# A change to a kernel

A Trainium2 kernel in raw Bass. Each change is traced through the code before it is run; then its result is given, and at the end why.

## The inputs

From the reference program:

~~~python
D_MODEL = 1024
BATCH = 1
SEQ = 256
DEPTH = 1
D_MIX = D_MODEL
ATTN_HEAD_DIM = 64
ATTN_HEADS = (D_MIX // 2) // ATTN_HEAD_DIM
ATTN_KV_HEADS = 2
ATTN_WIDTH = ATTN_HEADS * ATTN_HEAD_DIM
ATTN_KV_WIDTH = ATTN_KV_HEADS * ATTN_HEAD_DIM
WINDOW = 128
BLOCK = 128
ROPE_THETA = 10000.0
GLA_HEADS = 4
GLA_WIDTH = D_MIX - ATTN_WIDTH
GLA_DV = GLA_WIDTH // GLA_HEADS
GLA_DK = GLA_DV // 2
GLA_QK_WIDTH = GLA_HEADS * GLA_DK
GLA_GATE_RANK = 16
GLA_GATE_TAU = 16.0
GLA_CHUNK = 64
D_FF = 2816
PLE_DIM = 256
EPS = 1e-6
IN_SIZES = (ATTN_WIDTH, ATTN_KV_WIDTH, ATTN_KV_WIDTH,
            GLA_QK_WIDTH, GLA_QK_WIDTH, GLA_WIDTH, GLA_GATE_RANK, GLA_WIDTH)
D_IN = sum(IN_SIZES)
DEPTH_2 = 2
N_AB_LAYERS = (DEPTH_2 + 1) // 2
N_C_LAYERS = DEPTH_2 // 2
M_HEADS = 4
M_QK_DIM = 64
M_V_DIM = 128
M_CHUNK = 64
GATE_SOFTCAP = 15.0
G_HEADS = 4
G_K_DIM = 128
G_V_DIM = 128
G_CHUNK = 64
SHORT_CONV = 4
C_HEADS = 8
C_K_DIM = D_MODEL // C_HEADS
C_V_DIM = D_MODEL // C_HEADS
C_CHUNK = 32
def setup_inputs(seed=0):
    out = dict(first_inputs(seed))
    for name, value in second_inputs(seed + 1).items():
        if name != "x":
            out[name + "_2"] = value
    return out
def setup_inputs(seed=0):
    import zlib
    import numpy as np
    out = dict(_drawn_inputs(seed))
    spreads = {}
    factors = {'q_norm': 6.104,
     'k_norm': 5.215,
     'attn_sinks': 31.34,
     'ple_gate_norm': 3.801,
     'ffn_conv_b_2': 2.739}
    for name, (base, spread) in spreads.items():
        noise = np.random.default_rng([zlib.crc32(name.encode()), seed]).standard_normal(out[name].shape)
        drawn = base * np.exp(spread * noise) if base else spread * noise
        out[name] = __import__('jax').numpy.asarray(drawn.astype(out[name].dtype))
    for name, factor in factors.items():
        out[name] = (out[name] * factor).astype(out[name].dtype)
    return out
~~~

## The kernel

This version passes the check below. Parts that the changes do not touch are left out, as marked.

~~~python
from contextlib import ExitStack
import numpy as np
import concourse.bass as bass
from concourse import mybir
F32 = mybir.dt.float32
F32R = mybir.dt.float32r
U32 = mybir.dt.uint32
ALU = mybir.AluOpType
ACT = mybir.ActivationFunctionType
AX_X = mybir.AxisListType.X
P = 128
SEQ = 256
NT = SEQ // P
D = 1024
KC = D // P
# ... lines 16 to 19 left out
BANK = 512
RING = 6
# ... lines 22 to 49 left out
class Steps:
# ... lines 51 to 53 left out
    def sem(self, name):
        if name not in self.sems:
            self.sems[name] = self.ctx.enter_context(self.nc.semaphore(name))
        return self.sems[name]
    def did(self, engine, name):
        assert name not in self.made, name
        self.count[engine] = self.count.get(engine, 0) + 1
        self.made[name] = (f"{engine}_done", self.count[engine])
        return self.sem(f"{engine}_done"), 1
    def after(self, name):
        if self.numbered is None:
            return self.sem("pe_done"), 1
        s, n = self.numbered[name]
        return self.sem(s), n
def build(nc, A, out, numbered, stop=None):
    const_at, _ = shape_constants()
    ctx = ExitStack()
    with ctx:
        steps = Steps(nc, ctx, numbered)
        after = steps.after
        def sb(name, shape, dt=F32):
            return ctx.enter_context(nc.sbuf_tensor(name, shape, dt))
        def sem(name):
            return ctx.enter_context(nc.semaphore(name))
# ... lines 78 to 80 left out
        xh = sb("xh", [P, KC, SEQ], F32R)
        xl = sb("xl", [P, KC, SEQ], F32R)
# ... lines 83 to 86 left out
        const = sb("const", [P, A["const"].shape[1]])
# ... lines 88 to 90 left out
        psum = ctx.enter_context(nc.psum_tensor("psum", [P, 8, BANK], F32))
# ... lines 92 to 100 left out
        def bank(b, a=0, n=BANK):
            return psum[:, b, a:a + n]
# ... lines 103 to 107 left out
        cg = arena[:, 2048:4096].rearrange("p (a g c t) -> p a g c t", a=2, g=2, c=2)
        nrm = arena[:, 11776:13824].rearrange("p (t d) -> p t d", t=NT)
        emb = arena[:, 0:2048].rearrange("p (t d) -> p t d", t=NT)
        sgm = arena[:, 2048:4096].rearrange("p (t d) -> p t d", t=NT)
        taps = sb("taps", [P, 2, 4, 2 * FC])
        p_hi, p_lo = sb("p_hi", [P, 2, SEQ], F32R), sb("p_lo", [P, 2, SEQ], F32R)
        rope = arena[:, 11168:11680].rearrange("p (a b n) -> p a b n", a=2, b=2)
        loaded = [sem(f"loaded{n}") for n in range(RING)]
        hi_done = sem("hi_done")
        lo_done = sem("lo_done")
        used = sem("used")
        sg_ready = sem("sg_ready")
        hp_ready = sem("hp_ready")
        hid_turn = sem("hid_turn")
        hid_hi = sem("hid_hi")
        hid_lo = sem("hid_lo")
        conv_mid = sem("conv_mid")
        conv_one = sem("conv_one")
        conv_all = sem("conv_all")
# ... lines 127 to 132 stand in the diff
        out_sem = sem("stored")
        ng = A["norm_gains_2"]
        GAINS = [("ffn0", [A["ffn1_norm"][0]], "first_gain"), ("mix0", [A["mix_norm"][0]], "mix0.n11"),
                 ("ffn1", [A["ffn2_norm"][0]], "ffn1.n11"), ("emb", [A["ple_norm"][0]], "emb.e1"),
                 ("ple", [A["ple_gate_norm"][0]], "ple.n11"),
                 ("ab", [ng[0, 0]], "ab.n11"), ("abh", [A["ab_m_norm_2"][0], A["ab_g_norm_2"][0]], "ab.last"),
                 ("abp", [ng[0, 1]], "abo.p11"),
                 ("ffn2", [ng[0, 2]], "ffn2.n11"), ("ffn2p", [ng[0, 3]], "ffn2.p11"),
                 ("hg", [ng[1, 0]], "hg.n11"), ("hgh", [A["c_norm_2"][0]], "hg.last"), ("hgp", [ng[1, 1]], "hgo.p11"),
                 ("ffn3", [ng[1, 2]], "ffn3.n11"), ("ffn3p", [ng[1, 3]], "ffn3.p11")]
        gain_at, counts = {}, [0, 0]
        for n, (name, parts, last_use) in enumerate(GAINS):
            counts[n % 2] += 16 * len(parts) if n else 0
            gain_at[name] = (n, counts[n % 2])
        def pool_gain(pool, name):
            n, _ = gain_at[name]
            if n >= 2:
                pool.wait_ge(*after(GAINS[n - 2][2]))
# ... lines 151 to 162 left out
        SWIGLU = [(A["ffn1_w_gate"][0], A["ffn1_w_up"][0], A["ffn1_w_down"][0]),
                  (A["ffn2_w_gate"][0], A["ffn2_w_up"][0], A["ffn2_w_down"][0])]
        CONVFF = [(A["ffn_w_up_2"][l][:, 0:F], A["ffn_w_up_2"][l][:, F:2 * F], A["ffn_w_down_2"][l]) for l in range(2)]
        FFN = SWIGLU + CONVFF
# ... lines 167 to 169 left out
            total_slots += slots
        def sp_slot(sp, s, i, shape, parts):
            if not (isinstance(i, int) and s + RING * i < RING):
                sp.wait_ge(lo_done, 2 * (s - RING) + 2 + 2 * RING * i)
            a, b = shape
            view = raw[:, s % RING, 0:a * b].rearrange("p (a b) -> p a b", a=a)
            for where, src in parts:
                dst = view[where] if isinstance(where, tuple) else view[:, where, :]
                sp.dma_start(dst, src).then_inc(loaded[s % RING], 16)
        def sp_gate_up(sp, s, i, n, g, halves=(0, 1)):
            wg, wu, _ = FFN[n]
            for k in halves:
                sp_slot(sp, s + k, i, (4, 512), [
                    ((slice(None), slice(None), slice(256 * j, 256 * j + 256)),
                     w.rearrange("(k p) n -> p k n", p=P)[:, 4 * k:4 * k + 4, bass.ds(g * GROUP, GROUP)])
                    for j, w in enumerate((wg, wu))])
        def sp_down(sp, s, i, n, g):
            wd = FFN[n][2].rearrange("(f p) n -> p f n", p=P)
# ... lines 188 to 201 stand in the diff
                sp_gate_up(sp, s - 2, 0, n, 0)
            else:
                sp_first_slot(sp)
                sp_gate_up(sp, 0, 0, 0, 0, halves=(1,))
            def body(i):
                for half in range(2):
                    sp_gate_up(sp, s + 3 * half, i, n, i * 2 + half + 1)
                    sp_down(sp, s + 3 * half + 2, i, n, i * 2 + half)
            ffn_loop(sp, body)
            s += 3 * (GROUPS - 3)
            for m in (0, 1):
                sp_gate_up(sp, s + 2 * m, 0, n, GROUPS - 2 + m)
            for m in range(3):
                sp_down(sp, s + 4 + m, 0, n, GROUPS - 3 + m)
        def ffn_loop(eng, body):
            body(0)
            with eng.Fori(1, GROUPS // 2 - 1) as i:
                body(i)
# ... lines 220 to 223 left out
        def split_hi(act, p, shape=(4, 512), i=0):
            if p == 0:
                act.wait_ge(first_half_in, 32)
            elif p % 2 == 0 or p == 1:
                act.wait_ge(loaded[(p // 2) % RING], 32 * (p // 2 // RING + 1) + 32 * i)
            if not (isinstance(i, int) and p + 2 * RING * i < RING):
                act.wait_ge(used, p - RING + 1 + 2 * RING * i)
            r, hi, _ = piece_of(p, shape)
            nc.scalar.activation(hi, r, ACT.Copy).then_inc(hi_done, 1)
        def split_lo(dve, p, shape=(4, 512), i=0):
            dve.wait_ge(hi_done, p + 1 + 2 * RING * i)
            r, hi, lo = piece_of(p, shape)
            nc.vector.tensor_tensor(lo, r, hi.bitcast(F32), ALU.subtract).then_inc(lo_done, 1)
        def gate_piece(p):
            r, _, _ = piece_of(p, (8, 16))
            both = whi[:, p % RING, 0:128].rearrange("p (k h n) -> p k h n", k=4, h=2)
            return r.rearrange("p (k n) -> p k n", k=4), both[:, :, 0, :], both[:, :, 1, :]
        def split_gate_hi(act, p, m):
            if m == 0:
                act.wait_ge(loaded[(p // 2) % RING], 32 * (p // 2 // RING + 1))
            act.wait_ge(used, p - RING + 1)
            r, hi, _ = gate_piece(p)
            nc.scalar.activation(hi, r, ACT.Copy).then_inc(hi_done, 1)
        def split_gate_lo(dve, p, m):
            dve.wait_ge(hi_done, p + 1)
            r, hi, lo = gate_piece(p)
            nc.vector.tensor_tensor(lo, r, hi.bitcast(F32), ALU.subtract).then_inc(lo_done, 1)
        def weights(p, a, b):
            return (whi[:, p % RING, 0:a * b].rearrange("p (a b) -> p a b", a=a),
                    wlo[:, p % RING, 0:a * b].rearrange("p (a b) -> p a b", a=a))
        def three(pe_out, sh, sl, mh, ml, start, stop):
            nc.tensor.matmul(pe_out, sh, mh, start=start, stop=False, skip_group_check=True)
            nc.tensor.matmul(pe_out, sh, ml, start=False, stop=False, skip_group_check=True)
            return nc.tensor.matmul(pe_out, sl, mh, start=False, stop=stop, skip_group_check=True)
        def pe_turn(pe, X, t, b, to, tile, ready):
            pe.wait_ge(*after(ready))
            for c in range(4):
                last = nc.tensor.transpose(bank(to, c * P, P), tile[:, t, b * BANK + c * P:b * BANK + c * P + P], ident)
            last.then_inc(*steps.did("pe", f"{X}.T{t}{b}"))
        def turned(t, b, at):
            return (bank(at).rearrange("p (c t) -> p c t", c=4),
                    xh[:, 4 * b:4 * b + 4, t * P:t * P + P], xl[:, 4 * b:4 * b + 4, t * P:t * P + P])
        def act_turn(act, X, t, b, at):
            src, hi, _ = turned(t, b, at)
            act.wait_ge(*after(f"{X}.T{t}{b}"))
            nc.scalar.activation(hi, src, ACT.Copy).then_inc(*steps.did("act", f"{X}.xh{t}{b}"))
        def dve_turn(dve, X, t, b, at):
            src, hi, lo = turned(t, b, at)
            dve.wait_ge(*after(f"{X}.xh{t}{b}"))
            nc.vector.tensor_tensor(lo, src, hi.bitcast(F32), ALU.subtract).then_inc(*steps.did("dve", f"{X}.xl{t}{b}"))
        half_power = few.take(64)
        first_gain_rows = arena[0:KC, 8192:8192 + P]
        first_gain = few.take(KC)
        opening_dump = arena[:, 6144:8192].rearrange("p (t d) -> p t d", t=NT)
        def act_rstds(act, name, r, total, count):
            nc.scalar.activation(r, total, ACT.Ln, scale=1.0 / count, bias=eps_col).then_inc(*steps.did("act", f"{name}.log"))
            act.wait_ge(*after(f"{name}.log"))
            nc.scalar.activation(r, r, ACT.Exp, scale=-0.5).then_inc(*steps.did("act", name))
# ... lines 282 to 296 left out
        def turn_bank(X, t, b):
            return (4 if X == "hg" else 0) + 2 * t + b
# ... lines 299 to 303 left out
        def cut(tile, t, b):
            return tile[:, t, b * BANK:b * BANK + BANK]
# ... lines 306 to 309 left out
        def act_squares(act, src, total, t, b, done, dump=None):
            nc.scalar.activation(cut(nrm, t, b) if dump is None else dump, src, ACT.Square, scale=float(D) ** -0.5, accum_out=total[:, 2 * t + b:2 * t + b + 1])\
                .then_inc(*steps.did("act", done))
        def act_between(act, prev, X):
# ... lines 314 to 323 left out
            def gate(t, b):
                act.wait_ge(*product_ready(prev, t, b))
                nc.scalar.activation(cut(sgm, t, b), bank(2 * t + b), ACT.Sigmoid).then_inc(*steps.did("act", f"ple.g{t}{b}"))
            def squares(t, b):
                wait_h(act, prev, t, b)
                act_squares(act, cut(h, t, b), row_sums(X)[0], t, b, f"{X}.ss{t}{b}",
                            cut(opening_dump, t, b) if X in SCALED_LATE else None)
                if b == 0 and prev != "ple":
                    act_first_half(act, X, "ss", t)
            def turn(t, b):
                act_turn(act, X, t, b, turn_bank(X, t, b))
# ... lines 335 to 359 left out
            elif X in TILE_FIRST:
# ... lines 361 to 369 left out
                first_pieces(split_hi, act, X, (2,))
                if X == "ple":
                    squares(1, 0)
                turn(0, 0)
                if X == "mix0":
                    squares(1, 0)
                turn(0, 1)
                if prev == "ple":
                    gate(1, 1)
                    first_pieces(split_hi, act, X, (3,))
                if X == "ple":
                    squares(1, 1)
                    act_rstd(act, X, "ss", 1)
                    first_pieces(split_hi, act, X, (3,))
# ... lines 384 to 387 left out
                if prev == "ple":
                    squares(1, 0)
                else:
                    first_pieces(split_hi, act, X, (3,))
                squares(1, 1)
# ... lines 393 to 395 left out
            elif X in SCALED_LATE:
                squares(0, 0)
                turn(0, 0)
                squares(0, 1)
                turn(0, 1)
                squares(1, 0)
                first_pieces(split_hi, act, X, (2,))
                squares(1, 1)
                first_pieces(split_hi, act, X, (3,))
                turn(1, 0)
                turn(1, 1)
                for t in range(NT):
                    act_rstd(act, X, "ss", t)
                return
            else:
                squares(0, 0)
                squares(0, 1)
                act_rstd(act, X, "ss", 0)
                squares(1, 0)
                turn(0, 0)
                turn(0, 1)
                squares(1, 1)
                act_rstd(act, X, "ss", 1)
            if X:
                if X in ROWS_FIRST and not post:
                    first_pieces(split_hi, act, X, (2, 3))
                turn(1, 0)
                turn(1, 1)
        def wait_h(eng, prev, t, b):
# ... lines 425 to 485 stand in the diff
            def turn(t, b):
# ... lines 487 to 511 stand in the diff
            nc.scalar.activation(r[:, t:t + 1], total[:, 2 * t:2 * t + 1], ACT.Identity, bias=eps_col)\
                .then_inc(*steps.did("act", f"{part}.{ss}m{t}"))
        def act_rstd(act, part, ss, t):
            total, r = row_sums(part)
            m = r[:, t:t + 1]
            act.wait_ge(*after(f"{part}.{ss}{t}1"))
            act.wait_ge(*after(f"{part}.{ss}m{t}"))
            nc.scalar.activation(m, total[:, 2 * t + 1:2 * t + 2], ACT.Ln, bias=m).then_inc(*steps.did("act", f"{part}.{ss}n{t}"))
            act.wait_ge(*after(f"{part}.{ss}n{t}"))
            nc.scalar.activation(m, m, ACT.Exp, scale=-0.5).then_inc(*steps.did("act", f"{part}.{ss}r{t}"))
        def pool_between(pool, prev, X):
            if prev != "ple":
                return
            total, r = row_sums(X)
            for t in range(NT):
                m = r[:, t:t + 1]
                pool.wait_ge(*after(f"{X}.ss{t}0"))
                nc.gpsimd.tensor_scalar(m, total[:, 2 * t:2 * t + 1], EPS, None, ALU.add).then_inc(*steps.did("pool", f"{X}.ssm{t}"))
# ... lines 530 to 534 left out
        def dve_between(dve, prev, X):
            post = prev in POST
            def product_gain(t, b):
# ... lines 538 to 542 left out
                nc.vector.tensor_tensor(cut(nrm, t, b), bank(2 * t + b), g[:, b * BANK:b * BANK + BANK], ALU.mult)\
                    .then_inc(*steps.did("dve", f"{prev}.p{t}{b}"))
            def gated(t, b):
                dve.wait_ge(*after(f"ple.g{t}{b}"))
                nc.vector.tensor_tensor(cut(sgm, t, b), cut(sgm, t, b), cut(emb, t, b), ALU.mult).then_inc(*steps.did("dve", f"ple.m{t}{b}"))
            def add(t, b):
                hh = cut(h, t, b)
# ... lines 550 to 552 left out
                elif post:
                    dve.wait_ge(*after(f"{prev}.psr{t}"))
                    dve.wait_ge(*after(f"{prev}.p{t}{b}"))
                    last = nc.vector.scalar_tensor_tensor(hh, cut(nrm, t, b), row_sums(prev)[1][:, t:t + 1], hh, ALU.mult, ALU.add)
                else:
# ... lines 558 to 560 left out
                    last = nc.vector.tensor_tensor(hh, hh, cut(sgm, t, b), ALU.add)
                last.then_inc(*steps.did("dve", f"{prev}.h{t}{b}"))
            def normed(t, b):
                g = gain_of(dve, X)[:, b * BANK:b * BANK + BANK]
                if X in SCALED_LATE:
                    dve.wait_ge(*after(f"{prev}.h{t}{b}"))
                    nc.vector.tensor_tensor(cut(nrm, t, b), cut(h, t, b), g, ALU.mult).then_inc(*steps.did("dve", f"{X}.n{t}{b}"))
                    return
                dve.wait_ge(*after(f"{X}.ssr{t}"))
                nc.vector.scalar_tensor_tensor(cut(nrm, t, b), cut(h, t, b), row_sums(X)[1][:, t:t + 1],
                                               g, ALU.mult, ALU.mult)\
                    .then_inc(*steps.did("dve", f"{X}.n{t}{b}"))
            def turn(t, b):
                dve_turn(dve, X, t, b, turn_bank(X, t, b))
# ... lines 575 to 680 left out
        def pe_idle_products(pe, n, to):
            for _ in range(n):
                nc.tensor.matmul(bank(to), zero_r[:, :], hidh[:, 0, :, :], start=True, stop=True, skip_group_check=True)
        def pe_between(pe, X, piece=None):
# ... lines 685 to 690 left out
            if X == "ple":
                pe_turn_second(pe, X)
                pe.wait_ge(*after("ple.xl01"))
# ... lines 694 to 699 left out
            if piece and X not in ROWS_FIRST:
                pe.wait_ge(*after(f"{X}.xl00"))
                piece(0, 0)
                piece(0, 1)
                pe.wait_ge(*after(f"{X}.xl01"))
                piece(0, 2)
            if X in ROWS_FIRST:
                pe_idle_products(pe, IDLE_TURN[X], 6 if X == "hg" else 4)
                pe.wait_ge(*after(f"{X}.xl00"))
                piece(0, 0)
                piece(0, 1)
                if prev in POST:
                    pe.wait_ge(*after(f"{X}.xl01"))
# ... lines 713 to 723 left out
                pe.wait_ge(*after(f"{X}.xl01"))
# ... lines 725 to 754 left out
        def pe_piece(pe, p, hi, lo, start, i=0, tile=None):
            pe.wait_ge(lo_done, p + 1 + 2 * RING * i)
            wh, wl = weights(p, 1, D)
# ... lines 758 to 761 left out
            if tile != 0:
                last.then_inc(used, 1)
        def pe_last_pieces(pe, X, p, parts, split=(), ready={}, turned=False):
# ... lines 765 to 774 left out
            for at, (t, b, n) in enumerate(order):
                if turned and at in (0, 2 * len(parts)):
                    pe.wait_ge(*after(f"{X}.xl{t}1"))
                if n not in waited:
# ... lines 779 to 781 left out
                    pe.wait_ge(lo_done, p + n + 1)
                if (t, b, n) == (1, 1, early):
                    pe_turn_first(pe, following)
                hi, lo = parts[n]
                tok, col = slice(t * P, t * P + P), slice(b * BANK, b * BANK + BANK)
                wh, wl = weights(p + n, 1, D)
                last = three(bank(2 * t + b), hi[:, tok], lo[:, tok], wh[:, 0, col], wl[:, 0, col],
                             start=False, stop=(n == len(parts) - 1))
                if (t, b) == (1, 1):
                    last.then_inc(used, 1)
# ... lines 792 to 799 left out
        def pe_unit(pe, p, rows=(), columns=(), shape=(4, 512), which=(0, 1, 2, 3), tile=None, done=None):
            for k in which:
                pe.wait_ge(lo_done, p + k + 1)
                wh, wl = weights(p + k, shape[0] // 2, shape[1])
# ... lines 804 to 814 left out
                if done and k == which[-1]:
                    last.then_inc(*steps.did("pe", done))
                elif not done and tile != 0:
                    last.then_inc(used, 1)
# ... lines 819 to 827 left out
        def pe_rows_piece(pe, n, t, k):
# ... lines 829 to 831 left out
            pe.wait_ge(lo_done, p + 1)
            wh, wl = weights(p, 2, 512)
# ... lines 834 to 837 left out
            if t == 1:
                last.then_inc(used, 1)
            elif k == 3 and n >= 2:
                last.then_inc(*steps.did("pe", f"{X}.row0"))
        def act_first_row(act, n):
            act.wait_ge(*after(f"ffn{n}.row0"))
            nc.scalar.activation(first_rows[:, 0, :], bank(0), ACT.Copy).then_inc(*steps.did("act", f"ffn{n}.copied0"))
        def dve_first_row(dve, n):
            dve.wait_ge(used, 2 * first_slot[f"ffn{n}"] + 4)
# ... lines 847 to 855 left out
        def pe_gate_up(pe, n, g, q, p, i, after_piece={}):
            if not isinstance(g, int) or n * GROUPS + g >= 2:
                pe.wait_ge(hid_lo, g + n * GROUPS - 1)
            for k in range(4):
                if isinstance(g, int) and g == 0 and k % 2 == 0:
                    wait_turned(pe, f"ffn{n}", k // 2)
                pe.wait_ge(lo_done, p + k + 1 + 2 * RING * i)
                wh, wl = weights(p + k, 2, 512)
# ... lines 864 to 877 left out
                last.then_inc(used, 1)
# ... lines 879 to 922 left out
        def act_hidden(act, n, g, q, p, i, last_piece=None):
# ... lines 924 to 927 left out
            else:
                act.wait_ge(used, p + 2 * RING * i - (0 if first else 2))
# ... lines 930 to 952 left out
        def dve_hidden(dve, n, g, q, i):
# ... lines 954 to 966 left out
            for j in range(2):
                count = 2 * g + 2 * (G0 - 2 * GROUPS) + j + 1
                dve.wait_ge(conv_mid, count)
                for k, done in ((1, conv_one), (0, conv_all)):
# ... lines 971 to 978 left out
                    last.then_inc(done, 1)
# ... lines 980 to 982 left out
        def act_hid_hi(act, n, g, q, p, i):
# ... lines 984 to 987 left out
            if not (isinstance(g, int) and g < 2):
                act.wait_ge(used, p - 6 + 2 * RING * i)
            nc.scalar.activation(hidh[:, q], hidden_columns(q) if n < 2 else hp[:, q], ACT.Copy).then_inc(hid_hi, 1)
# ... lines 991 to 1069 left out
        def first_pieces(split, eng, st, which):
            for k in which if st in stages else ():
                if st in ("ple", "ab"):
                    if st == "ple":
                        split(eng, 2 * first_slot["emb"] + k, (2, D))
                    elif k < 4:
                        split(eng, 2 * first_slot["ab"] + k, (4, 512))
                    else:
                        (split_gate_hi if split is split_hi else split_gate_lo)(eng, 2 * first_slot["ab"] + k, k - 4)
                else:
                    split(eng, 2 * first_slot[st] + k)
# ... lines 1081 to 1136 left out
        def pe_g_k(pe, which):
# ... lines 1138 to 1140 left out
            for k in which:
                pe.wait_ge(lo_done, p + k + 1)
                wh, wl, rank = rank_weights(p + k)
                for kk in range(2):
# ... lines 1145 to 1149 left out
                    nc.tensor.matmul(psum[0:32, 6, 0:256], rank[:, kk, :], xh[:, kc, :], start=(kc == 0), stop=False,
                                     skip_group_check=True)
                    last = nc.tensor.matmul(psum[0:32, 6, 0:256], rank[:, kk, :], xl[:, kc, :], start=False,
                                            stop=(kc == KC - 1), skip_group_check=True)
                last.then_inc(used, 1)
        def rank_weights(p):
            hi = whi[:, p % RING, 0:576].rearrange("p (k n) -> p k n", k=2)
# ... lines 1157 to 1162 left out
        def split_rank_hi(act, p):
            if p % 2 == 0:
                act.wait_ge(loaded[(p // 2) % RING], 32 * (p // 2 // RING + 1))
            act.wait_ge(used, p - RING + 1)
            hi = whi[:, p % RING, 0:576].rearrange("p (k n) -> p k n", k=2)[:, :, 0:272]
            nc.scalar.activation(hi, rank_raw(p), ACT.Copy).then_inc(hi_done, 1)
        def split_rank_lo(dve, p):
            dve.wait_ge(hi_done, p + 1)
            r, (wh, wl, rank) = rank_raw(p), rank_weights(p)
            nc.vector.tensor_tensor(rank[:, :, 16:32], r[:, :, 256:272], rank[:, :, 0:16].bitcast(F32), ALU.subtract)
            nc.vector.tensor_tensor(wl, r[:, :, 0:256], wh.bitcast(F32), ALU.subtract).then_inc(lo_done, 1)
# ... lines 1174 to 1176 left out
        A_PARTS = {"q": (8, slice(0, 8), psum[:, 0:2, :], qn, qr, arena[:, 6784:7808], "a.sq"),
                   "k": (2, slice(8, 10), psum[:, 2:4, 0:128], kn, kr, tmp[:, 0:256], "a.v")}
        def pool_rope(pool):
            pool.wait_ge(params, PARAMS)
            for n, g in enumerate(("q_norm", "k_norm")):
                c, s_ = (rope[:, n, m, :].rearrange("p (t d) -> p t d", t=NT) for m in range(2))
                lo, hi = slice(0, 32), slice(32, 64)
# ... lines 1184 to 1188 left out
        def act_a_q_squares(act):
            act.wait_ge(used, piece_at("mix0", 1))
            nc.scalar.activation(sq_rows[:, :, 0:512], psum[:, 0:2, :], ACT.Square).then_inc(*steps.did("act", "a.sq"))
        def act_a_k_squares(act):
            act.wait_ge(*after("a.kv"))
            nc.scalar.activation(sq_rows[:, :, 512:640], psum[:, 2:4, 0:128], ACT.Square).then_inc(*steps.did("act", "a.sk"))
            nc.scalar.activation(av, psum[:, 2:4, 128:256], ACT.Copy).then_inc(*steps.did("act", "a.v"))
# ... lines 1196 to 1205 left out
        def dve_a_rope(dve, name):
            heads, _, src, n, o, t_, ready = A_PARTS[name]
# ... lines 1208 to 1211 left out
            lo, hi = slice(0, 32), slice(32, 64)
# ... lines 1213 to 1215 left out
            nc.vector.tensor_tensor(t_[:, :, :, lo], src[:, :, :, hi], over(s_[:, :, lo]), ALU.mult).then_inc(*steps.did("dve", f"a.{name}l"))
            nc.vector.tensor_tensor(t_[:, :, :, hi], src[:, :, :, lo], over(s_[:, :, hi]), ALU.mult).then_inc(*steps.did("dve", f"a.{name}h"))
            dve.wait_ge(*after(f"a.{name}h"))
            nc.vector.tensor_tensor(o, n, t_, ALU.add).then_inc(*steps.did("dve", f"a.{name}o"))
        def dve_a_scale(dve, name):
            heads, at, _, _, o, _, _ = A_PARTS[name]
# ... lines 1222 to 1231 left out
        def pe_a_turn(pe):
# ... lines 1233 to 1241 left out
            last.then_inc(*steps.did("pe", "a.T"))
        def act_a_turned(act):
            act.wait_ge(*after("a.T"))
            nc.scalar.activation(rows(qT), psum[:, 0:2, :], ACT.Copy).then_inc(*steps.did("act", "a.qT"))
        def dve_a_turned(dve):
            dve.wait_ge(*after("a.T"))
# ... lines 1248 to 1264 left out
        def dve_a_softmax(dve, tiles):
            sink = spread["attn_sinks"].rearrange("p (i q) -> p q i", q=2)
            for t, (scores, mask, banks, width) in enumerate(((s0, cst("own"), [[0], [1]], P),
# ... lines 1268 to 1286 left out
                nc.vector.tensor_tensor(by_head(a_exs), sink, by_head(a_max), ALU.subtract).then_inc(*steps.did("dve", f"a.sm{t}"))
# ... lines 1288 to 1336 left out
        def dve_a_out(dve):
            dve.wait_ge(*after("a.O"))
            for t in range(NT):
                heads = lambda a: a.rearrange("p (i q d) -> p q i d", q=2, d=64)
                nc.vector.tensor_tensor(heads(mix[:, t, 0:512]), heads(bank(t)),
                                        a_den[:, 8 * t:8 * t + 8].rearrange("p (q i) -> p q i", q=2).unsqueeze(3)
                                        .broadcast_to([P, 2, 4, 64]), ALU.mult).then_inc(*steps.did("dve", f"a.mix{t}"))
# ... lines 1344 to 1356 left out
        def act_g_q(act):
            act.wait_ge(used, piece_at("mix0", 2))
            nc.scalar.activation(gq, bank(4), ACT.Copy, scale=0.125).then_inc(*steps.did("act", "g.q"))
        def dve_g_k(dve):
            dve.wait_ge(used, piece_at("mix0", 3))
# ... lines 1362 to 1366 left out
        def act_g_v(act):
            act.wait_ge(used, piece_at("mix0", 4))
            act.wait_ge(*after("a.T"))
            for t, b in ((0, 3), (1, 7)):
                nc.scalar.activation(gv[:, t, :], bank(b), ACT.Copy).then_inc(*steps.did("act", f"g.v{t}"))
# ... lines 1372 to 1374 left out
        def pe_g_alpha(pe):
            pe.wait_ge(*after("g.rT"))
            for c in range(2):
                last = nc.tensor.matmul(bank(6, c * 256, 256), gate_up[:, c * P:c * P + P], glrT, start=(c == 0), stop=True,
                                        skip_group_check=True)
# ... lines 1380 to 1385 left out
        def act_g_alpha(act):
# ... lines 1387 to 1389 left out
            nc.scalar.activation(lt, lt, ACT.Exp, scale=-1.0).then_inc(*steps.did("act", "g.exp"))
            act.wait_ge(*after("g.exp"))
            nc.scalar.activation(lt, lt, ACT.Ln, bias=1.0).then_inc(*steps.did("act", "g.ln"))
        def dve_g_log(dve):
            dve.wait_ge(*after("g.ln"))
            nc.vector.scalar_tensor_tensor(la, la, 0.0, lt, ALU.min, ALU.subtract).then_inc(*steps.did("dve", "g.la"))
# ... lines 1396 to 1414 left out
        def dve_level_l(dve, X, n, half, q, k, e, l, ready=()):
# ... lines 1416 to 1427 left out
        ALL_LEVELS = [P] + LEVELS
# ... lines 1429 to 1453 left out
        def pe_g_levels(pe):
            for s in range(1, len(G_ORDER)):
# ... lines 1456 to 1459 left out
                if s in (3, 4, 5, 6):
                    k, t = divmod(s - 3, 2)
                    pe.wait_ge(*after(f"mix0o.xl{t}0"))
                    pe_out(pe, "mix0o", k, tile=t)
            pe_out(pe, "mix0o", 2, tile=0)
        def dve_g_put(dve, s):
# ... lines 1466 to 1478 left out
            half = ALL_LEVELS[n]
# ... lines 1480 to 1510 left out
        def act_g_gate(act):
            act.wait_ge(used, piece_at("mix0o", 0))
# ... lines 1513 to 1670 left out
        def pe_turn_p(pe):
# ... lines 1672 to 1675 left out
            last.then_inc(*steps.did("pe", "emb.T"))
        def act_turn_p(act):
            act.wait_ge(*after("emb.T"))
            nc.scalar.activation(p_hi[:, :, :], bank(6).rearrange("p (c t) -> p c t", c=2), ACT.Copy).then_inc(*steps.did("act", "emb.xh"))
        def dve_turn_p(dve):
            dve.wait_ge(*after("emb.xh"))
            nc.vector.tensor_tensor(p_lo[:, :, :], bank(6).rearrange("p (c t) -> p c t", c=2), p_hi[:, :, :].bitcast(F32), ALU.subtract)\
                .then_inc(*steps.did("dve", "emb.xl"))
        def pe_ple(pe):
            pe.wait_ge(*after("emb.xl"))
            p = 2 * first_slot["emb"]
            for c in range(2):
                pe.wait_ge(lo_done, p + c + 1)
                wh, wl = weights(p + c, 1, D)
# ... lines 1690 to 1693 left out
                last.then_inc(used, 1)
# ... lines 1695 to 1698 left out
        def act_ple(act):
            total = emb_sums[0]
            act.wait_ge(used, 2 * first_slot["ple"])
# ... lines 1702 to 1713 left out
        def dve_ple(dve):
            _, r = emb_sums
# ... lines 1716 to 1762 left out
        def act_conv_first(act, name):
            act.wait_ge(used, ab_p[name] + 4)
            b = conv_banks(name)
            for c in range(4):
                last = nc.scalar.activation(Y[name][:, c * 256:c * 256 + 256], bank(b[c // 2], (c % 2) * 256, 256), ACT.Identity,
                                            scale=conv_tap(name, 3, c))
# ... lines 1769 to 1782 left out
        def pe_ab_first(pe):
            def piece(t, k):
                pe_unit(pe, ab_p["mv"], rows=[(0, 512, [bank(0), bank(1)], (True, True))], which=(k,), tile=t)
            pe_between(pe, "ab", piece)
            for m in range(2):
                pe.wait_ge(lo_done, ab_p["small"] + m + 1)
                for kk in range(4):
# ... lines 1790 to 1792 left out
                    last = nc.tensor.matmul(psum[0:32, 7, 0:256], both, xl[:, kc, :], start=False, stop=(kc == KC - 1),
                                            skip_group_check=True)
                last.then_inc(used, 1)
# ... lines 1796 to 1801 left out
            last.then_inc(*steps.did("pe", "gate.T"))
            pe_unit(pe, ab_p["mqk"], columns=columns, which=(1, 2, 3))
        gate_cols = arena[0:32, 4096:4352]
        def act_gate_cols(act):
            act.wait_ge(used, ab_p["small"] + 2)
            nc.scalar.activation(gate_cols, psum[0:32, 7, 0:256], ACT.Copy).then_inc(*steps.did("act", "gate.cols"))
        def dve_gates(dve):
            dve.wait_ge(*after("gate.T"))
# ... lines 1810 to 1815 left out
        def act_gates(act):
            act.wait_ge(*after("gate.b"))
            nc.scalar.activation(by_t(gth), by_t(gz)[:, :, 0:8], ACT.Tanh, scale=1.0 / 15.0).then_inc(*steps.did("act", "gate.th"))
# ... lines 1819 to 1822 left out
            nc.scalar.activation(e[:, :, 4:8], e[:, :, 4:8], ACT.Exp, scale=-1.0).then_inc(*steps.did("act", "gate.ea"))
            nc.scalar.activation(e[:, :, 0:4], by_t(gcap)[:, :, 4:8], ACT.Exp, scale=-1.0).then_inc(*steps.did("act", "gate.ef"))
            nc.scalar.activation(e[:, :, 8:12], by_t(gz)[:, :, 12:16], ACT.Exp, scale=-1.0).then_inc(*steps.did("act", "gate.eb"))
# ... lines 1826 to 1832 left out
        def dve_gate_logs(dve):
# ... lines 1834 to 1836 left out
            nc.vector.scalar_tensor_tensor(l[:, :, 4:8], by_t(gz)[:, :, 8:12], 0.0, e[:, :, 4:8], ALU.max, ALU.add)\
                .then_inc(*steps.did("dve", "gate.sp"))
            dve.wait_ge(*after("gate.sp"))
# ... lines 1840 to 1876 left out
        def dve_delta_exponents(dve):
# ... lines 1878 to 1884 left out
            nc.vector.tensor_tensor(glast, glast, c[:, 0, 4:8], ALU.subtract).then_inc(*steps.did("dve", "dlast"))
# ... lines 1886 to 1904 left out
        def dve_m_v(dve):
            dve.wait_ge(used, ab_p["mv"] + 4)
# ... lines 1907 to 1978 left out
        def dve_row_scale(dve, name, dst, r, ready, done):
# ... lines 1980 to 1982 left out
            nc.vector.tensor_tensor(heads4(dst), psum[:, b:b + 2, :].rearrange("p t (k d) -> p t k d", k=4), spread_heads(r), ALU.mult)\
                .then_inc(*steps.did("dve", done))
# ... lines 1985 to 2060 left out
        def act_delta_start(act):
            act.wait_ge(*after("dN.T"))
            src = psum[:, 0:2, :].rearrange("p t (k n) -> p (t k) n", k=4)
            top, low = halves
# ... lines 2065 to 2073 left out
        def pe_delta_level(pe, n, part):
            top, low = halves
# ... lines 2076 to 2123 left out
        def dve_delta_level(dve, n, between=lambda: None):
            four = lambda a: a.rearrange("p (k n) -> p k n", k=4)
            half = lambda a, t: a[:, t * 512:t * 512 + 512]
            twice = lambda a, t: half(a, t).rearrange("p (k j n) -> p k j n", k=4, j=2)
            both = lambda a: four(a).unsqueeze(2).broadcast_to([P, 4, 2, HALF])
            top, low = halves
# ... lines 2130 to 2516 left out
        def dve_h_put(dve, g):
# ... lines 2518 to 2528 left out
            half = ALL_LEVELS[n] if n < len(ALL_LEVELS) else 0
# ... lines 2530 to 2778 left out
        def _(sp):
# ... lines 2780 to 2794 left out
        def _(pool):
# ... lines 2796 to 2830 left out
        def _(act):
# ... lines 2832 to 2847 left out
        def _(dve):
# ... lines 2849 to 2866 left out
        def _(pe):
# ... lines 2868 to 2880 left out
def kernel(**inputs):
# ... lines 2882 to 2887 left out
    def program(numbered):
        nc = _bacc.Bacc("TRN2", target_bir_lowering=False, num_devices=1)
        A = {name[3:]: nc.dram_tensor(name, a.shape, _mybir.dt.from_np(a.dtype), kind="ExternalInput").ap()
# ... lines 2891 to 2893 left out
    _, numbering = program(None)
    nc, _ = program(numbering)
    r = _run(nc, [arrays], core_ids=[0])
    return r.results[0]["out_0"]
~~~

## The check

Each version is built for the chip and then run in the instruction-level simulator with its race detector on. The run must end, and the outputs must be finite and agree with the reference within bounds. A version can fail by a data race, a semaphore race, a deadlock, NaN or inf, wrong values, a read of memory that it has not written, or a refusal by the build. The simulator fills memory that was never written with NaN and refuses most reads of bytes that still belong to an earlier tile.

## Change 1, to the kernel above

~~~diff
--- before.py
+++ after.py
@@ -127,6 +127,7 @@
         params = sem("params")
         p_in = sem("p_in")
         x_in = [sem(f"x_in{t}") for t in range(NT)]
+        x_half_in = [sem(f"x_half_in{t}") for t in range(NT)]
         gains_in = [sem(f"gain_in{n}") for n in range(2)]
         first_gain_in = sem("first_gain_in")
         first_half_in = sem("first_half_in")
@@ -188,14 +189,18 @@
             sp_slot(sp, s, i, (2, D), [(slice(c, c + 1), wd[:, bass.ds(g * 2 + c, 1), :]) for c in range(2)])
         def sp_first_slot(sp):
             view = raw[:, 0, :].rearrange("p (k n) -> p k n", k=4)
-            sp_x(sp, 0)
-            for k, done in ((0, first_half_in), (2, loaded[0])):
+            def half(k, done):
                 for j, w in enumerate(FFN[0][0:2]):
                     sp.dma_start(view[:, k:k + 2, 256 * j:256 * j + 256],
                                  w.rearrange("(k p) n -> p k n", p=P)[:, k:k + 2, 0:GROUP]).then_inc(done, 16)
-            sp_x(sp, 1)
-        def sp_x(sp, t):
-            sp.dma_start(h[:, t, :], A["x"][0, t * P:t * P + P, :]).then_inc(x_in[t], 16)
+            sp_x(sp, 0, 0, x_half_in[0])
+            half(0, first_half_in)
+            sp_x(sp, 1, 0, x_half_in[1])
+            half(2, loaded[0])
+            sp_x(sp, 0, 1, x_in[0])
+            sp_x(sp, 1, 1, x_in[1])
+        def sp_x(sp, t, b, done):
+            sp.dma_start(cut(h, t, b), A["x"][0, t * P:t * P + P, b * BANK:b * BANK + BANK]).then_inc(done, 16)
         def sp_ffn(sp, n):
             s = first_slot[f"ffn{n}"] + 2
             if n:
@@ -425,61 +430,62 @@
             eng.wait_ge(*after(f"{prev}.h{t}{b}"))
         def act_opening(act):
             X = "ffn0"
-            def high(t, b):
-                act.wait_ge(*after(f"{X}.n{t}{b}"))
-                _, hi, _ = turned(t, b, 0)
-                nc.scalar.activation(hi, first_columns(t, b), ACT.Copy).then_inc(*steps.did("act", f"{X}.xh{t}{b}"))
+            def high(t):
+                act.wait_ge(*after(f"{X}.T{t}1"))
+                act.wait_ge(*after("first_gain"))
+                turns, hi, _ = turned(t, 1, turn_bank(X, t, 1))
+                for c in range(4):
+                    nc.scalar.activation(hi[:, c], turns[:, c], ACT.Identity, scale=first_gain[:, 4 + c:5 + c])\
+                        .then_inc(*steps.did("act", f"{X}.xh{t}1{c}"))
             def squares(t, b):
-                if b == 0:
-                    act.wait_ge(x_in[t], 16)
+                act.wait_ge((x_half_in, x_in)[b][t], 16)
                 act_squares(act, cut(h, t, b), row_sums(X)[0], t, b, f"{X}.ss{t}{b}", cut(opening_dump, t, b))
-            high(0, 0)
             first_pieces(split_hi, act, X, (0, 1))
-            high(0, 1)
-            squares(0, 0)
-            first_pieces(split_hi, act, X, (2,))
-            squares(0, 1)
-            high(1, 0)
-            high(1, 1)
-            first_pieces(split_hi, act, X, (3,))
-            squares(1, 0)
-            squares(1, 1)
+            high(0)
+            high(1)
+            first_pieces(split_hi, act, X, (2, 3))
+            for t in range(NT):
+                squares(t, 0)
+                squares(t, 1)
             for t in range(NT):
                 act_first_half(act, X, "ss", t)
                 act_rstd(act, X, "ss", t)
-        def first_columns(t, b):
-            return cut(nrm, t, b).rearrange("p (c t) -> p c t", c=4)
         def dve_opening(dve):
             X = "ffn0"
-            def scaled(t, b):
-                dve.wait_ge(*after(f"{X}.T{t}{b}"))
-                nc.vector.tensor_tensor(first_columns(t, b), bank(turn_bank(X, t, b)).rearrange("p (c t) -> p c t", c=4),
-                                        first_gain[:, 4 * b:4 * b + 4].unsqueeze(2).broadcast_to([P, 4, P]), ALU.mult)\
-                    .then_inc(*steps.did("dve", f"{X}.n{t}{b}"))
-            def low(t, b):
-                dve.wait_ge(*after(f"{X}.xh{t}{b}"))
-                _, hi, lo = turned(t, b, 0)
-                nc.vector.tensor_tensor(lo, first_columns(t, b), hi.bitcast(F32), ALU.subtract)\
-                    .then_inc(*steps.did("dve", f"{X}.xl{t}{b}"))
+            def high(t):
+                dve.wait_ge(*after(f"{X}.T{t}0"))
+                turns, hi, _ = turned(t, 0, turn_bank(X, t, 0))
+                nc.vector.tensor_tensor(hi, turns, first_gain[:, 0:4].unsqueeze(2).broadcast_to([P, 4, P]), ALU.mult)\
+                    .then_inc(*steps.did("dve", f"{X}.xh{t}0"))
+                dve.wait_ge(*after(f"{X}.xh{t}0"))
+            def low(t, b, chunks):
+                turns, hi, lo = turned(t, b, turn_bank(X, t, b))
+                if b == 1:
+                    dve.wait_ge(*after(f"{X}.xh{t}13"))
+                for c in chunks:
+                    g = first_gain[:, 4 * b + c:4 * b + c + 1]
+                    nc.vector.scalar_tensor_tensor(lo[:, c], turns[:, c], g, hi[:, c].bitcast(F32), ALU.mult, ALU.subtract)\
+                        .then_inc(*steps.did("dve", f"{X}.xl{t}{b}{c}"))
             dve.wait_ge(*after("first_gain.T"))
             nc.vector.tensor_copy(first_gain, bank(6, 0, KC)).then_inc(*steps.did("dve", "first_gain"))
             dve.wait_ge(*after("first_gain"))
-            scaled(0, 0)
-            scaled(0, 1)
-            low(0, 0)
-            first_pieces(split_lo, dve, X, (0, 1))
-            low(0, 1)
-            scaled(1, 0)
-            scaled(1, 1)
-            low(1, 0)
+            high(0)
+            low(0, 0, (0, 1))
+            first_pieces(split_lo, dve, X, (0,))
+            high(1)
+            low(1, 0, (0, 1))
+            low(0, 0, (2, 3))
+            first_pieces(split_lo, dve, X, (1,))
+            low(1, 0, (2, 3))
+            low(0, 1, range(4))
             first_pieces(split_lo, dve, X, (2,))
-            low(1, 1)
+            low(1, 1, range(4))
             first_pieces(split_lo, dve, X, (3,))
         def pe_opening(pe, piece):
             X = "ffn0"
             pe.wait_ge(*after("zero_r"))
             pe.wait_ge(*after("hid_zero"))
-            pe_idle_products(pe, 6, 4)
+            pe_idle_products(pe, 4, 4)
             pe.wait_ge(first_gain_in, 16)
             pe.wait_ge(*after("ident"))
             nc.tensor.transpose(bank(6, 0, KC), first_gain_rows, ident[0:KC, 0:KC]).then_inc(*steps.did("pe", "first_gain.T"))
@@ -487,25 +493,41 @@
                 for c in range(4):
                     last = nc.tensor.transpose(bank(turn_bank(X, t, b), c * P, P), h[:, t, b * BANK + c * P:b * BANK + c * P + P], ident)
                 last.then_inc(*steps.did("pe", f"{X}.T{t}{b}"))
-            pe.wait_ge(x_in[0], 16)
+            wh, wl = weights(0, 2, 512)
+            def product(t, x, w, kk, start=False):
+                return nc.tensor.matmul(bank(4 + t), x[:, kk, t * P:t * P + P], w[:, kk, :], start=start, stop=False,
+                                        skip_group_check=True)
+            pe.wait_ge(x_half_in[0], 16)
             turn(0, 0)
-            turn(0, 1)
-            pe_idle_products(pe, 4, 4)
-            pe.wait_ge(*after(f"{X}.xl00"))
-            piece(0, 0)
-            pe.wait_ge(x_in[1], 16)
+            pe_idle_products(pe, 2, 5)
+            pe.wait_ge(*after(f"{X}.xh00"))
+            pe.wait_ge(hi_done, 1)
+            product(0, xh, wh, 0, True)
+            product(0, xh, wh, 1)
+            for kk in range(2):
+                pe.wait_ge(*after(f"{X}.xl00{kk}"))
+                product(0, xl, wh, kk)
+            pe.wait_ge(x_half_in[1], 16)
             turn(1, 0)
-            turn(1, 1)
-            piece(0, 1)
-            pe.wait_ge(*after(f"{X}.xl10"))
-            piece(1, 0)
-            piece(1, 1)
-            pe.wait_ge(*after(f"{X}.xl01"))
-            piece(0, 2)
-            pe.wait_ge(*after(f"{X}.xl11"))
-            piece(1, 2)
-            piece(0, 3)
-            piece(1, 3)
+            pe.wait_ge(lo_done, 1)
+            product(0, xh, wl, 0)
+            product(0, xh, wl, 1)
+            pe.wait_ge(*after(f"{X}.xh10"))
+            for kk in range(2):
+                product(1, xh, wh, kk, kk == 0)
+                product(1, xh, wl, kk)
+            for kk in range(2):
+                pe.wait_ge(*after(f"{X}.xl10{kk}"))
+                last = product(1, xl, wh, kk)
+            last.then_inc(used, 1)
+            for t in range(NT):
+                pe.wait_ge(x_in[t], 16)
+                turn(t, 1)
+            for k in range(1, 4):
+                for t in range(NT):
+                    for c in (2 * k, 2 * k + 1):
+                        pe.wait_ge(*after(f"{X}.xl{t}{c // 4}{c % 4}"))
+                    piece(t, k)
         def act_first_half(act, part, ss, t):
             total, r = row_sums(part)
             act.wait_ge(*after(f"{part}.{ss}{t}0"))
~~~

### Trace

1. Hunks in order.
- New semaphores `x_half_in[0..1]`.
- `sp_first_slot` / `sp_x`: x now arrives as four [128, 512] DMAs. Column half 0 signals `x_half_in[t]`, half 1 signals `x_in[t]`, interleaved with the two half-slot weight loads.
- `act_opening`: ACT builds `xh` only for b=1, per chunk, from banks 1 and 3. Squares move to the end.
- `dve_opening`: DVE builds `xh` for b=0 from banks 0 and 2, and all `xl` per chunk. `nrm` staging is gone.
- `pe_opening`: idle counts become 4 (bank 4) and 2 (bank 5). Piece 0 is written out as `product` into `bank(4 + t)`, and the second turns move after it.

2. Do the x loads cover every read? `cut(h, t, b)` and the DRAM slice `b * BANK:b * BANK + BANK` match in shape. Each semaphore gets one +16 and is waited at 16. PE waits `x_half_in[0]` before `turn(0, 0)`, `x_half_in[1]` before `turn(1, 0)` and `x_in[t]` before `turn(t, 1)`. ACT squares wait on `(x_half_in, x_in)[b][t]`, the right one for each half. `cut` is defined inside `build` before the engine blocks, and `sp_x` calls it only when those run. Users of h after the opening follow PE products that depend on all four turns, so both halves are ordered.

3. Weights: `half(0, first_half_in)` makes two DMAs, 32 in all, and `split_hi(0)` waits for 32. `half(2, loaded[0])` again gives 32, and p=1 waits `loaded[0]` at 32. The counts are as before. The Trainium skill's DMA page warns that partial counts on a shared semaphore prove nothing; here each wait equals the full total issued to that point.

4. Names. DVE makes `xh00`, `xh10` and `xl{t}{b}{c}`, 16 of the latter: calls (0,0) with chunks 0,1 then 2,3; (1,0) likewise; (0,1) and (1,1) with all four. ACT makes `xh01c` and `xh11c`. None is made twice, so the `made` assertion holds. The old names `ffn0.n..`, `ffn0.xl{t}{b}` and `ffn0.xh{t}1` vanish. Does anything still ask for them? `pe_gate_up` calls `wait_turned(pe, f"ffn{n}", k // 2)` at g == 0. The body of `wait_turned` and the caller are left out. Group 0 of ffn0 is done by the opening's pieces, and GAINS names `first_gain` for ffn0. No printed line requests a removed name; the unseen ones remain a residual risk.

5. Deadlock trace.
- DVE: first gain, then `high(0)` needs T00, which PE issues right after bank 6's transpose. Then xl000 and xl001, then `split_lo(0)` needs hi_done 1.
- ACT performs split_hi 0 and 1 first, with no dependence on PE, so hi_done reaches 2.
- PE: xh00, hi_done 1, two products, xl000, xl001, `turn(1, 0)`, lo_done 1.
- DVE `high(1)` waits T10. PE has already issued that turn and it depends only on earlier items.
- PE waits xh10, xl100 and xl101. DVE supplies these before it waits on anything further.
- PE then issues T01 and T11. ACT `high(0)` and `high(1)` complete, then split_hi 2 and 3 (p < 6, so no `used` wait).
- DVE meanwhile does xl002, xl003, split_lo 1, xl102, xl103, waits xh013, makes xl01*, then split_lo 2 (hi_done 3), xl11*, split_lo 3.
- PE k=1 needs c=2,3 in both t; k=2 needs `xl{t}10`, `xl{t}11`; k=3 needs `xl{t}12`, `xl{t}13`. The lo_done values 2, 3 and 4 arrive. No cycle exists.

6. Does PE read `whi` too early through `pe.wait_ge(hi_done, 1)`? hi_done is incremented only by ACT in order, the first time for p=0, attached to the activation. That read is ordered, and the `wl` products come after lo_done 1.

7. Same-engine read after write: the skill's VectorE page says DRAIN does not protect this. `high(t)` ends with a DVE wait on `xh{t}0`, so the subtracts are safe. For b=1, `low` waits `xh{t}13`, the last of four in-order ACT increments, so it covers chunks 0 to 2 too. ACT's read of `first_gain` waits on `after("first_gain")`, and DVE waits on it itself.

8. PSUM collisions. Banks are T00:0, T01:1, T10:2, T11:3, product 4 and 5, gain 6. DVE reads bank 0 while PE writes 4, 5, 2, 1 or 3. DVE reads bank 2 after T10. ACT reads bank 1 after T01 while PE may write 3. DVE touches 1 only after xh013, and 3 only after xh113, when ACT has left each. Bank 6 is copied by DVE while PE is on banks 0, 4 and 5. Before PE leaves the opening it has waited for every xl, so all reads of banks 0 to 3 are finished. No two engines share a bank.

9. Accumulation. The idle products on bank 4 end before `product(0, xh, wh, 0, True)`, whose start clears the bits. For t=1, `kk == 0` gives start once on bank 5, after the idle writes there. Terms for t=0 are xh·wh (kk 0,1), xl·wh (0,1), xh·wl (0,1); for t=1 all six appear too. That equals the three products of `three` for two chunks. `used` rises once for piece 0, on the last t=1 product, as `piece(1, 0)` did through `if t == 1`. The bank used by `pe_rows_piece` for n=0 is left out, so whether it equals 4 + t is not shown; the old idle bank 4 and turn banks 0 to 3 are compatible with it.

10. Operands. DVE `tensor_tensor` has one PSUM input and one SBUF broadcast. `scalar_tensor_tensor` takes `turns[:, c]` from PSUM, a [P,1] fp32 scalar and `hi` from SBUF: a single PSUM tensor, all starting at partition 0. ACT Identity with an AP scale has the form `act_conv_first` uses. `hi` is written as F32R by DVE. Does that round? The Trainium skill does not say. `lo` is computed from the `hi` stored, so if the write rounds, the sum is exact to fp32; `lo` itself was already written this way.
The arithmetic turned·gain − hi matches the old staging in `nrm`, and the gain columns `4 * b + c` match the old slice.

11. Squares dump into arena 6144:8192, clear of `first_gain_rows` at 8192. They still finish on ACT before `act_rstd` and everything ACT does afterwards, so the relation to later arena use is kept. `hidh` is still read only as zeros, before any hidden value can exist.

12. Weighing: no certain fault was found. The riskiest access is PE reading `xh` chunks 4 to 7, written by ACT while PE waits only on DVE's `xl{t}1c`. It is closed by `dve.wait_ge(*after(f"{X}.xh{t}13"))`. Residual doubts are the hidden bank in `pe_rows_piece`, an unseen user of a removed name, and rounding of the DVE-written `hi`. The forecast is a pass.

Verdict before the run: it passes the check (chance of passing: 82 in 100).

### Result

The version passed the check. It also gave the right result on a Trainium2 chip.

## Why change 1 passed

A near version failed with a data race:

~~~text
PsumBankConflict: PSUM bank conflict (core 0): DVE READ(psum) and the earlier Activation READ(psum) both use PSUM bank 1, partitions 0-31, and nothing orders them: the earlier instruction is Activation instruction #7 and engine DVE is only synchronized with Activation instructions through #4.
Prior Instruction I-951 : ACT Activation out=[dt.float32r@xh_set+1792:[[2048, 128], [1, 128]]] in=[dt.float32@psum_set+896:[[4096, 128], [1, 128]], 0, dt.float32@small_set+71:[[1280, 128], [1, 1]], 0] func=ActivationFunctionType.Identity  update:S[act_done]++1
[cut]
~~~

From that version to this one:

~~~diff
--- before.py
+++ after.py
@@ -461,7 +461,7 @@
             def low(t, b, chunks):
                 turns, hi, lo = turned(t, b, turn_bank(X, t, b))
+                if b == 1:
+                    dve.wait_ge(*after(f"{X}.xh{t}13"))
                 for c in chunks:
-                    if b == 1:
-                        dve.wait_ge(*after(f"{X}.xh{t}1{c}"))
                     g = first_gain[:, 4 * b + c:4 * b + c + 1]
                     nc.vector.scalar_tensor_tensor(lo[:, c], turns[:, c], g, hi[:, c].bitcast(F32), ALU.mult, ALU.subtract)\
~~~

The opening splits each second-half turn bank between two readers. ACT reads bank 1 or 3 in four `ACT.Identity` chunks to make `xh`, then DVE reads the same bank to make `xl`. Both are only reads and the chunks are disjoint, yet the PSUM skill page says that any two engines on one bank and quadrant at once collide, ScalarE read with VectorE read included.

The line that keeps it right is `dve.wait_ge(*after(f"{X}.xh{t}13"))`, placed before the chunk loop. ACT increments `act_done` in order, so this wait means that all four ACT reads of the bank have ended.

The near version waited inside the loop for `xh{t}1{c}`. That ordered the data of one chunk, but not the bank. Its message shows this: the ACT read at `psum_set+896` is 512 + 384, chunk 3 of bank 1, writing `xh_set+1792`, which is 7 × 256. That is the instruction named `xh013`, Activation #7. DVE was synchronized only through #4, three earlier, which is `xh010`. So DVE's chunk 0 read could meet ACT's later reads. The DVE instruction itself is cut from the message; it is likely the `xl010` subtract.

The trace in hindsight. The forecast was right. Step 8 decided it: "DVE touches 1 only after xh013, and 3 only after xh113". Step 12 names the same line, though for the `xh` data rather than the bank.

Step 8 is false in "Bank 6 is copied by DVE while PE is on banks 0, 4 and 5". After `first_gain.T`, PE works on banks 0 and 5; its products on bank 4 wait for `xh00`, which DVE makes after the copy. The idle work on bank 4 comes before the transpose.

Steps 4 and 9 rested on left-out lines (`wait_turned`, the bank in `pe_rows_piece`), and step 10 left the rounding of `hi` open. The simulator pass and the correct chip result settle the left-out lines for this version, but not whether the write of `hi` rounds, since the outputs need only agree within bounds.

To carry over. When two engines both read one PSUM bank and quadrant in chunks, check that the second engine waits for the first engine's last access there, since a wait for the matching chunk orders the data but not the bank.
